# A change to a kernel

A Trainium2 kernel in raw Bass. Each change is traced through the code before it is run; then its result is given, and at the end why.

## The inputs

From the reference program:

~~~python
D_MODEL = 1024
BATCH = 1
SEQ = 512
DEPTH = 1
CHUNK = 64
MIX_WIDTH = D_MODEL
A_HEADS = 8
A_KV_HEADS = 2
A_HEAD_DIM = 64
A_WIDTH = A_HEADS * A_HEAD_DIM
WINDOW = 128
WINDOW_CHUNKS = max(1, round(WINDOW / CHUNK))
B_HEADS = 4
B_KEY_DIM = 128
B_VAL_DIM = 128
B_WIDTH = B_HEADS * B_VAL_DIM
ROPE_BASE = 10000.0
GN_EPS = 1e-5
REL_BUCKETS = 32
REL_MAX_DIST = 128
N_GROUPS = 4
EXPERTS_PER_GROUP = 4
N_EXPERTS = N_GROUPS * EXPERTS_PER_GROUP
TOP_K_IN_GROUP = 2
D_EXPERT = 512
RMS_EPS = 1e-6
IN_SPLITS = [A_WIDTH, A_KV_HEADS * A_HEAD_DIM, A_KV_HEADS * A_HEAD_DIM,
             B_HEADS * B_KEY_DIM, B_HEADS * B_KEY_DIM, B_WIDTH, B_WIDTH]
IN_COLS = sum(IN_SPLITS)
kernel_name = "hymba_swa_sink_retention_hier_moe"
_drawn_inputs = setup_inputs
def setup_inputs(seed: int = 0) -> dict:
    key = jax.random.key(seed)
    ks = jax.random.split(key, 17)
    f = jnp.float32
    nrm = lambda k, shape, s: jax.random.normal(k, shape, f) * s
    return {
        "x": nrm(ks[0], (BATCH, SEQ, D_MODEL), 1.0),
        "norm1_g": 1.0 + nrm(ks[1], (DEPTH, D_MODEL), 0.01),
        "w_in": nrm(ks[2], (DEPTH, D_MODEL, IN_COLS), D_MODEL ** -0.5),
        "attn_sinks": nrm(ks[3], (DEPTH, A_HEADS), 0.5),
        "rel_bias": nrm(ks[4], (REL_BUCKETS, A_HEADS), 0.5),
        "ret_gn_g": 1.0 + nrm(ks[5], (DEPTH, B_WIDTH), 0.01),
        "w_out": nrm(ks[6], (DEPTH, MIX_WIDTH, D_MODEL), MIX_WIDTH ** -0.5),
        "norm2_g": 1.0 + nrm(ks[7], (DEPTH, D_MODEL), 0.01),
        "router_group_w": nrm(ks[8], (DEPTH, D_MODEL, N_GROUPS), D_MODEL ** -0.5),
        "router_group_b": nrm(ks[9], (DEPTH, N_GROUPS), 0.01),
        "router_expert_w": nrm(ks[10], (DEPTH, D_MODEL, N_EXPERTS), D_MODEL ** -0.5),
        "router_expert_b": nrm(ks[11], (DEPTH, N_EXPERTS), 0.01),
        "w_gate": nrm(ks[12], (DEPTH, N_EXPERTS, D_MODEL, D_EXPERT), D_MODEL ** -0.5),
        "w_up": nrm(ks[13], (DEPTH, N_EXPERTS, D_MODEL, D_EXPERT), D_MODEL ** -0.5),
        "w_down": nrm(ks[14], (DEPTH, N_EXPERTS, D_EXPERT, D_MODEL), D_EXPERT ** -0.5),
        "final_norm_g": 1.0 + nrm(ks[15], (D_MODEL,), 0.01),
    }
def setup_inputs(seed=0):
    import zlib
    import numpy as np
    out = dict(_drawn_inputs(seed))
    spreads = {}
    factors = {'norm1_g': 3.044,
     'attn_sinks': 64.0,
     'ret_gn_g': 5.344,
     'norm2_g': 4.455,
     'router_group_b': 36.768,
     'router_expert_b': 16.765,
     'final_norm_g': 32.846}
    for name, (base, spread) in spreads.items():
        noise = np.random.default_rng([zlib.crc32(name.encode()), seed]).standard_normal(out[name].shape)
        drawn = base * np.exp(spread * noise) if base else spread * noise
        out[name] = __import__('jax').numpy.asarray(drawn.astype(out[name].dtype))
    for name, factor in factors.items():
        out[name] = (out[name] * factor).astype(out[name].dtype)
    return out
~~~

## The kernel

This version passes the check below. Parts that the changes do not touch are left out, as marked.

~~~python
from contextlib import ExitStack
import math
import numpy as np
import concourse.bass as bass
from concourse import mybir
P = 128
ALU = mybir.AluOpType
ACT = mybir.ActivationFunctionType
F32 = mybir.dt.float32
F32R = mybir.dt.float32r
I32 = mybir.dt.int32
BF16 = mybir.dt.bfloat16
AX_X = mybir.AxisListType.X
D = 1024
S = 512
T = S // P
KD = D // P
# ... lines 18 to 21 left out
E = N_GROUPS * PER_GROUP
# ... lines 23 to 30 left out
GRAN = 2048
SEG = 512
NA, NB, NO = 3, 8, 4
N1 = NA + NB + NO
RING1, RING2, SPLIT = 4, 12, 3
# ... lines 36 to 42 stand in the diff
C_UPPER, C_COS, C_DECAY, C_BUCKET, C_END = 340, 468, 980, 2004, 2324
O_QA, O_KA, O_VA = 8192, 10240, 10752
# ... lines 45 to 49 left out
O_GAIN = 26624
# ... lines 51 to 82 left out
def used_value(g):
    return tile_value(g, T - 1) if g < N1 else 4 * N1 + (g - N1 + 1)
# ... lines 85 to 88 left out
def build(nc, x, norm1_g, w_in, attn_sinks, rel_bias, ret_gn_g, w_out, norm2_g, rg_w, rg_b, re_w, re_b,
          w_gate, w_up, w_down, final_g, table, out):
    ctx = ExitStack()
    with ctx:
        cursor = [(nc.sbuf_base + 63) // 64 * 64]
        def sb(name, width, dt=F32):
            t = nc.alloc_sbuf_tensor_at(name, [P, width], dt, offset=cursor[0])
            start = cursor[0]
            cursor[0] += (width * 4 + 31) // 32 * 32
            return t, start
        def sem(name):
            return ctx.enter_context(nc.semaphore(name))
        def dram(name, shape, dt):
            return nc.dram_tensor(name, shape, dt, kind="Internal").ap()
        hi_ring, _ = sb("hi_ring", SPLIT * GRAN, F32R)
        lo_ring, _ = sb("lo_ring", SPLIT * GRAN, F32R)
        act_hi, at_hi = sb("act_hi", 4096, F32R)
        act_lo, at_lo = sb("act_lo", 4096, F32R)
        res, _ = sb("res", T * D)
        keep, _ = sb("keep", C_KEEP)
        arena, _ = sb("arena", ARENA)
        sinks, _ = sb("sinks", 8)
        stat, _ = sb("stat", 48)
        norm_tmp, _ = sb("norm_tmp", 36)
        rbias, _ = sb("rbias", N_LOGITS)
        rw, _ = sb("rw", KD * N_LOGITS)
        meta_out, _ = sb("meta_out", T * 2 * 4, I32)
        slot_idx, _ = sb("slot_idx", 2 * T, I32)
# ... lines 117 to 123 stand in the diff
        silu_g = nc.alloc_sbuf_tensor_at("silu_g", [P, F], F32, offset=at_hi + 3584 * 4)
        hid = nc.alloc_sbuf_tensor_at("hid", [P, F], F32, offset=at_lo + 3584 * 4)
        ps = ctx.enter_context(nc.psum_tensor("ps", [P, 8, 512], F32))
        def region(o, n):
            return arena[:, o:o + n]
        ident = keep[:, C_IDENT:C_IDENT + P]
# ... lines 130 to 161 left out
        gain_cols = over[:, T * N_LOGITS:T * N_LOGITS + 2 * KD].bitcast(F32)
        gain1_col, gain2_col = gain_cols[:, 0:KD], gain_cols[:, KD:2 * KD]
        h2_buf = [region(O_XG, D), region(O_XG + D, D)]
        gain2 = region(O_GAIN, D)
# ... lines 166 to 171 stand in the diff
        tokens = stat[:, 24:24 + 2 * T]
# ... lines 173 to 178 stand in the diff
        joined = [region(10 * GRAN + i * D, D) for i in range(2)]
        res_t = res[:, :].rearrange("p (t d) -> p t d", t=T)
        ht_hi = act_hi[:, :].rearrange("p (k s) -> p k s", k=KD)
        ht_lo = act_lo[:, :].rearrange("p (k s) -> p k s", k=KD)
        xt = [(act_hi[:, b * D:(b + 1) * D].rearrange("p (k s) -> p k s", k=KD),
# ... lines 184 to 198 left out
        records = act_lo[:, 3584:4096].rearrange("p (t k e f) -> p k t e f", t=T, k=2, f=4)
        bn_raw = norm_tmp[:, 0:T * 6].rearrange("p (t c) -> p t c", t=T)
        bn_mv = norm_tmp[:, 24:24 + T * 2].rearrange("p (t c) -> p t c", t=T)
        gn_r = norm_tmp[:, 32:32 + T]
# ... lines 203 to 208 stand in the diff
        out_v = out.rearrange("b (t p) d -> t p (b d)", p=P)
# ... lines 210 to 217 stand in the diff
        rw_scaled = sem("rw_scaled")
        sinks_in, cos_in, rel_in, bias_in = sem("sinks_in"), sem("cos_in"), sem("rel_in"), sem("bias_in")
        gain_rows_in, gains_turned, gains_set = sem("gain_rows_in"), sem("gains_turned"), sem("gains_set")
        gain_in, keep_in, ident_in = sem("gain_in"), sem("keep_in"), sem("ident_in")
        w1_in = [sem(f"w1_in{s}") for s in range(RING1)]
        w2_in = [sem(f"w2_in{s}") for s in range(RING2)]
        hi_done, lo_done, mm_done = sem("hi_done"), sem("lo_done"), sem("mm_done")
# ... lines 225 to 245 left out
        sent_set, sent_out, meta_set, meta_sent = (
            sem(n) for n in ("sent_set", "sent_out", "meta_set", "meta_sent"))
# ... lines 248 to 253 stand in the diff
        down_ready = sem("down_ready")
        y_in = [sem(f"y_in{t}") for t in range(T)]
# ... lines 256 to 260 left out
        idx_ready, x3_ready, pool_passed = sem("idx_ready"), sem("x3_ready"), sem("pool_passed")
        unit_passed = sem("unit_passed")
        over_set, ov_w, ov_info, ov_rows, ov_sent, ov_pe, ov_act, ov_dve = (
            sem(n) for n in ("over_set", "ov_w", "ov_info", "ov_rows", "ov_sent", "ov_pe", "ov_act", "ov_dve"))
# ... lines 265 to 267 left out
        def long_lists(eng, unit, first=None, after=None, otherwise=None):
            eng.wait_ge(over_set, 1)
            total = eng.value_load(over[0:1, 2 * UNITS:2 * UNITS + 1], min_val=0, max_val=UNITS)
            with eng.If(total > 0):
# ... lines 272 to 275 left out
                with eng.Fori(0, S // P - 1) as r:
                    with eng.Fori(0, E) as e:
                        flag = eng.value_load(over[0:1, bass.ds(r * E + e, 1)], min_val=0, max_val=1)
                        with eng.If(flag > 0):
# ... lines 280 to 282 left out
                            eng.sem_inc(unit_passed, 1)
# ... lines 284 to 288 left out
        def raw(slot):
            return arena[:, slot * GRAN:(slot + 1) * GRAN]
# ... lines 291 to 308 left out
        def as_chunks(ap, n=SEG):
            return ap.rearrange("p (k n) -> p k n", n=n)
        block = ctx.enter_context(nc.Block())
        @block.sync
        def _(sp):
            def load_x(t):
                sp.dma_start(res_t[:, t, :], x_v[t]).then_inc(x_in[t], 16)
            def load1(g):
                if g >= RING1:
                    sp.wait_ge(lo_done, split_value(g - RING1))
# ... lines 319 to 343 left out
                sp.dma_start(dst, src).then_inc(w1_in[slot1(g)], 16)
            load_x(0)
            sp.dma_start(ident, table[:, C_IDENT:C_IDENT + P]).then_inc(ident_in, 16)
# ... lines 347 to 351 left out
            sp.dma_start(keep[:, P:C_KEEP], table[:, P:C_KEEP]).then_inc(keep_in, 16)
            for g in range(2, N1):
                load1(g)
            def load_expert(kind, e, half, slot):
                w = {"g": w_gate_v, "u": w_up_v}
# ... lines 357 to 363 stand in the diff
                return (-1, 0, 1, 0, 1, 2)[s // 2]
            for n in range(RING2):
                kind, e = ("g", 0) if n < 2 else (kind_of(n), expert_shift(n))
                if n < RING1:
                    sp.wait_ge(lo_done, split_value(N1 - RING1 + (n - N1) % RING1))
                elif n == RING1:
                    sp.wait_ge(m_turned, T)
                    sp.wait_ge(m_lo, T)
                elif n == O_P // GRAN:
                    sp.wait_ge(lg_ready, 2 * T)
                if n == RING2 - 4:
                    sp.wait_ge(rows_in[0], 16)
                if n in (RING1 + 1, RING1 + 3):
                    sp.wait_ge(h2_out[(n - RING1) // 2], 16)
                load_expert(kind, e, n % 2, n)
            with sp.Fori(1, E // 2 - 1) as q:
                for s in range(RING2):
                    sp.wait_ge(lo_done, q * RING2 + (split_value(N1 + s + RING2) - 2 * RING2))
                    load_expert(kind_of(s), q * 2 + expert_shift(s), s % 2, s)
            for s in range(RING2):
                sp.wait_ge(lo_done, split_value(N1 + N2 - 2 * RING2 + s))
                if s < 6:
                    load_expert(kind_of(s), E - 2 + expert_shift(s), s % 2, s)
                else:
                    kind, e = (("u", E - 1), ("d", E - 2), ("d", E - 1))[(s - 6) // 2]
                    load_expert(kind, e, s % 2, s)
# ... lines 390 to 397 stand in the diff
                for t in range(T):
                    for k in range(2):
                        sp.dma_start(raw(t)[:, k * D:(k + 1) * D],
                                     y_dram[k * S + t * P:k * S + (t + 1) * P, :]).then_inc(y_in[t], 16)
            long_lists(sp, load_unit, after=load_rows)
            for t in range(T):
                sp.wait_ge(o_final, t + 1)
                sp.dma_start(out_v[t], res_t[:, t, :]).then_inc(out_sent, 16)
            sp.wait_ge(out_sent, 16 * T)
        @block.gpsimd
        def _(pool):
            for i, g in enumerate((norm1_g, norm2_g)):
                pool.dma_start(gain_rows[KD * i:KD * (i + 1), :], bass.AP(g.tensor, 0, [[P, KD], [1, P]])).then_inc(gain_rows_in, 16)
            pool.dma_start(bucket[0:REL_BUCKETS, :], table[0:REL_BUCKETS, C_BUCKET:C_END]).then_inc(rel_in, 16)
            pool.dma_start(rel_w[0:REL_BUCKETS, :], rel_bias).then_inc(rel_in, 16)
            nc.gpsimd.memset(sentinel, NO_ROW).then_inc(sent_set, 1)
            nc.gpsimd.iota(meta_rec[:, :, :, 0], [[P, T], [0, 2]], base=0, channel_multiplier=1).then_inc(meta_set, 1)
            nc.gpsimd.iota(meta_rec[:, :, :, 1], [[P, T], [S, 2]], base=0, channel_multiplier=1).then_inc(meta_set, 1)
# ... lines 416 to 422 left out
            pool.dma_start(sinks[:, :], bass.AP(attn_sinks.tensor, 0, [[0, P], [1, 8]])).then_inc(sinks_in, 16)
# ... lines 424 to 426 left out
            pool.dma_start(gn_g, bass.AP(ret_gn_g.tensor, 0, [[0, P], [1, 512]])).then_inc(cos_in, 16)
            pool.wait_ge(rel_out, 16)
            pool.dma_start(skew_dram, bass.AP(rel_dram.tensor, 0, [[0, P], [1, A_HEADS * REL_LEN]])).then_inc(skew_out, 16)
# ... lines 430 to 433 left out
            pool.dma_start(rbias[:, 0:N_GROUPS], bass.AP(rg_b.tensor, 0, [[0, P], [1, N_GROUPS]])).then_inc(rbias_in, 16)
            pool.dma_start(rbias[:, N_GROUPS:], bass.AP(re_b.tensor, 0, [[0, P], [1, E]])).then_inc(rbias_in, 16)
# ... lines 436 to 442 left out
            pool.dma_start(gain2, bass.AP(norm2_g.tensor, 0, [[0, P], [1, D]])).then_inc(gain_in, 16)
            def index_records(i, t0, t1):
                pool.wait_ge(hot_ready, i)
                for f in range(2):
                    nc.gpsimd.tensor_tensor(records[:, :, t0:t1, :, f], pair_tiles[:, :, t0:t1, :],
                                            index_tiles[:, :, t0:t1, f:f + 1].to_broadcast([P, 2, t1 - t0, E]),
                                            ALU.mult).then_inc(index_ready, 1)
            for t in range(T - 1):
                pool.wait_ge(h2_ready, t + 1)
                pool.dma_start(h2_dram[t * P:(t + 1) * P, :], h2_buf[t % 2]).then_inc(h2_out[t % 2], 16)
            index_records(1, 0, EARLY)
            pool.wait_ge(h2_ready, T)
# ... lines 455 to 467 stand in the diff
                with pool.If(more > 1):
                    with pool.If(more > 2):
                        move(P)
                    with pool.Else():
                        move(3 * QUARTER)
                with pool.Else():
                    with pool.If(more > 0):
                        move(2 * QUARTER)
# ... lines 476 to 487 stand in the diff
                    y[0:n, :], None, bounds_check=last_row, oob_is_err=False).then_inc(y_sent[b], 16))
            def scatter(b, e):
                pool.wait_ge(y_scaled, e * 2 + 2)
                pool.sem_inc(pool_passed, 1)
# ... lines 492 to 499 stand in the diff
                nc.gpsimd.tensor_copy(row_info[:, 4 * b:4 * b + 3], meta[:, bass.ds(e * 4, 3)]).then_inc(info_ready, 1)
                pool.wait_ge(info_ready, e + 1)
                if not last:
                    scatter(b, e)
            pool.wait_ge(x_turned, 2)
            pool.wait_ge(rows_in[0], 16)
# ... lines 506 to 509 left out
            with pool.Fori(1, E // 2 - 2) as q:
                for b in range(2):
# ... lines 512 to 517 stand in the diff
                pool.wait_ge(ov_info, c * 16 + 16)
                pool.sem_inc(pool_passed, 1)
                pool.indirect_dma_start(x_rows[0], None, h2_dram, bass.IndirectOffsetOnAxis(ap=ov_row[:, 0:1], axis=0),
                                        bounds_check=last_token, oob_is_err=False).then_inc(ov_rows, 16)
                pool.wait_ge(ov_act, c * 4 + 4)
                pool.sem_inc(pool_passed, 1)
# ... lines 524 to 526 left out
            def write_records():
                pool.wait_ge(last_joined, 2)
                pool.sem_inc(pool_passed, 1)
# ... lines 530 to 540 left out
            def add_slabs():
                for b in range(2):
                    pool.wait_ge(y_sent[b], 16 * (E // 2 - 1))
                for k in range(2):
                    for t in range(T):
                        if k:
                            pool.wait_ge(y_in[t], 16)
                        pool.dma_start(res_t[:, t, :], y_dram[k * S + t * P:k * S + (t + 1) * P, :],
                                       accum_op=ALU.add).then_inc(y_in[t], 16)
            long_lists(pool, traffic_unit, first=write_records, otherwise=add_slabs)
        @block.scalar
        def _(act):
            def split_piece(g, piece):
                if piece == 0:
                    if g < N1:
                        act.wait_ge(w1_in[slot1(g)], w1_value(g))
                    else:
                        act.wait_ge(w2_in[g - N1], 16)
                    if g >= SPLIT:
                        act.wait_ge(mm_done, used_value(g - SPLIT))
                if g == 0 and piece == 0:
                    act.wait_ge(gains_set, 1)
                src, dst, _ = piece_views(g, piece)
# ... lines 564 to 661 left out
            for g, t in STEPS:
# ... lines 663 to 676 left out
                if g in VG_LAST:
                    pair = VG_LAST.index(g)
                    act.wait_ge(mm_done, tile_value(g, t))
# ... lines 680 to 723 left out
            nc.scalar.activation(stat[:, 47:48], eps[:, 0:1], ACT.Silu)
            def split(n, n12, uses):
# ... lines 726 to 747 stand in the diff
                                             ACT.Copy).then_inc(hid_hi, 1)
                    if c == 4:
                        act.wait_ge(mm_done, e * PER_E + used_value(N1 + 5))
                        nc.scalar.activation(silu_g[:, :], ps[:, 0, :], ACT.Silu).then_inc(silu_ready, 1)
                if last_two:
                    return
                if not first:
                    act.wait_ge(y_sent[b], e * 8 - 8 * b)
                act.wait_ge(info_ready, e + 1)
                for a in range(2):
                    if a == 0:
                        act.wait_ge(down_ready, e + 1)
                    else:
                        act.wait_ge(mm_done, e * PER_E + used_value(N1 + 7))
                    nc.scalar.activation(y_buf[b][:, a * 512:(a + 1) * 512], ps[:, 2 + a, :], ACT.Copy,
                                         scale=row_info[:, 4 * b + 2:4 * b + 3].bitcast(F32)).then_inc(y_scaled, 1)
            split(2, 2, 16)
            for a in range(2):
                act.wait_ge(x_turned, a + 1)
                nc.scalar.activation(xt[0][0][:, 4 * a:4 * a + 4, :],
                                     ps[:, 4 + a, :].rearrange("p (k s) -> p k s", k=4), ACT.Copy).then_inc(x_hi, 1)
            split(3, 3, 16)
            act.wait_ge(over_set, 1)
            act.wait_ge(mm_done, used_value(N1 + 1))
# ... lines 772 to 780 left out
            nc.scalar.activation(last_t[0], ps[:, 6, :].rearrange("p (k s) -> p k s", k=KF), ACT.Copy).then_inc(hid_hi, 1)
            split(N2 - 1, RING2 - 1, 16 * (E // 2))
            for i in range(2):
# ... lines 784 to 786 left out
                for a in range(2):
                    if a == 0:
                        act.wait_ge(down_ready, E - 1 + i)
                    else:
                        act.wait_ge(mm_done, used_value(N1 + N2 - 3 + 2 * i))
# ... lines 792 to 813 left out
        def _(dve):
            steps = [0]
            def step_done(ins):
                steps[0] += 1
                ins.then_inc(dve_step, 1)
                dve.wait_ge(dve_step, steps[0])
# ... lines 820 to 834 left out
            def row_lo(dst, bank, src_hi, ready, wait, done):
                dve.wait_ge(ready, wait)
                nc.vector.tensor_tensor(dst, ps[:, bank, :].rearrange("p (k s) -> p k s", k=4),
# ... lines 838 to 843 stand in the diff
            def turned_lo(t, b):
                row_lo(ht_lo[:, 4 * b:4 * b + 4, t * P:(t + 1) * P], 4 + t, ht_hi[:, 4 * b:4 * b + 4, t * P:(t + 1) * P],
# ... lines 846 to 848 left out
            nc.vector.tensor_copy(gain_cols, ps[:, 7, 0:2 * KD]).then_inc(gains_set, 1)
# ... lines 850 to 875 left out
            def softmax_logits(u):
# ... lines 877 to 893 left out
                nc.vector.tensor_tensor(sink_d[kv], sinks[:, heads], top, ALU.add).then_inc(logit_ready, 1)
# ... lines 895 to 908 left out
            def rotate(n):
                t = n % T
                v = ps[:, t, :].rearrange("p (h a c) -> p h a c", a=2, c=B_DIM // 2)
                own = rot[n % 2 if n < T else 0]
# ... lines 913 to 1021 left out
            def find_ranks(t0, t1, ahead):
                last = t1 == T
# ... lines 1024 to 1033 left out
            for g, t in STEPS:
# ... lines 1035 to 1058 left out
                if g in VG_LAST:
                    pair = VG_LAST.index(g)
                    if pair:
                        dve.wait_ge(silu_done, pair * T + t + 1)
                        nc.vector.tensor_tensor(gb[:, t, :], gb[:, t, :], gn_g[:, 256 * pair:256 * pair + 256],
                                                ALU.mult).then_inc(g_ready, 1)
                if k == SILU_SLOT + 1:
                    dve.wait_ge(silu_done, T)
                    nc.vector.tensor_tensor(gb, gb, gn_g[:, 0:256].unsqueeze(1).to_broadcast([P, T, 256]),
                                            ALU.mult).then_inc(g_ready, T)
# ... lines 1069 to 1081 left out
                if g in (N1 - 3, N1 - 1):
                    cols = (g - N1 + 3) // 2
                    dve.wait_ge(mm_done, tile_value(g, t))
                    v = res_t[:, t, cols * 512:cols * 512 + 512]
                    nc.vector.tensor_tensor(v, v, ps[:, t, :], ALU.add).then_inc(x2_ready, 1)
# ... lines 1087 to 1091 left out
                    gate(0, EARLY)
            def split(n, n12):
# ... lines 1094 to 1102 stand in the diff
            gate(EARLY, T)
            mark(1)
            find_ranks(EARLY, T, ps[:, 2, 0:(T - EARLY) * E])
            for t in range(EARLY, T):
                mark(t)
# ... lines 1108 to 1113 stand in the diff
            diff_tiles = top_diff.rearrange("p (t g j) -> p t g j", t=T, g=N_GROUPS)
            step_done(nc.vector.tensor_tensor(diff_tiles, diff_tiles, lg[:, :, 1:, :], ALU.mult))
# ... lines 1116 to 1121 stand in the diff
                step_done(nc.vector.scalar_tensor_tensor(quarters, count, float(QUARTER * i), quarters,
                                                         ALU.is_gt, ALU.add))
# ... lines 1124 to 1130 left out
            step_done(nc.vector.tensor_tensor(weight_lo, weight_flat, weight_hi.bitcast(F32), ALU.subtract))
            for f, part in ((2, weight_hi), (3, weight_lo)):
                nc.vector.tensor_tensor(records[:, :, :, :, f], pair_tiles,
# ... lines 1134 to 1140 stand in the diff
                                    .unsqueeze(2), AX_X, ALU.add).then_inc(info_made, 1)
            step_done(nc.vector.tensor_tensor(picked, pair_hot, slot_base.unsqueeze(1).to_broadcast([P, 2, T * E]),
                                              ALU.mult))
# ... lines 1144 to 1157 left out
            while shift < UNITS:
                a, b = flags[cur], flags[1 - cur]
                nc.vector.tensor_copy(b[:, 0:shift], a[:, 0:shift])
# ... lines 1161 to 1182 stand in the diff
            split(N2 - 2, RING2 - 2)
            row_lo(last_t[1], 6, last_t[0], hid_hi, E, hid_lo)
# ... lines 1185 to 1195 left out
            for i in range(2):
                for t in range(T):
                    c = i * T + t
                    nc.vector.tensor_scalar(tokens[:, c:c + 1], meta[:, 4 * (E - 2 + i):4 * (E - 2 + i) + 1], -float(t * P),
                                            None, ALU.add).then_inc(tokens_set, 1)
# ... lines 1201 to 1206 left out
            def gate_unit(r, e, c):
                dve.wait_ge(ov_act, c * 4 + 2)
                nc.vector.tensor_tensor(hid[:, :], silu_g[:, :], ps[:, 1, :], ALU.mult).then_inc(ov_dve, 1)
            def norm_out(t, rows=None):
# ... lines 1211 to 1214 left out
                if t == 0:
                    dve.wait_ge(gain_in, 32)
# ... lines 1217 to 1223 left out
            def join_last():
                last_rows_lo(1)
                dve.wait_ge(last_lo, 4)
                for i in range(2):
                    y_hi, y_lo = (v.bitcast(F32) for v in last_y[i])
                    nc.vector.tensor_tensor(joined[i], y_hi, y_lo, ALU.add).then_inc(last_joined, 1)
            def finish():
                for t in range(T + 1):
                    if t < T:
                        v = res_t[:, t, :]
                        dve.wait_ge(y_in[t], 32)
                        nc.vector.tensor_tensor(v, v, raw(t)[:, 0:D], ALU.add).then_inc(y_added, 1)
# ... lines 1236 to 1255 left out
        def _(pe):
# ... lines 1257 to 1260 left out
            def turn(bank, blocks):
                for i, blk in enumerate(blocks):
                    ins = nc.tensor.transpose(ps[:, bank, i * P:(i + 1) * P], blk, ident)
                return ins
            def keep_clock(n, bank):
                w = hi(N1)
                for _ in range(n):
                    nc.tensor.matmul(ps[:, bank, :], w[:, 0:P], w[:, 0:SEG], start=True, stop=True)
# ... lines 1269 to 1354 left out
            def turn_rot(n):
# ... lines 1356 to 1362 left out
                own = rot[n % 2 if n < T else 0]
# ... lines 1364 to 1507 left out
            keep_clock(1, 0)
            pe.wait_ge(index_ready, 4)
            for t in range(EARLY, T):
# ... lines 1511 to 1523 stand in the diff
                    ins = triple(ps[:, bank, :], acts[0][:, k0 + k, :], acts[1][:, k0 + k, :],
                                 as_chunks(hi(N1 + n12))[:, k, :], as_chunks(lo(N1 + n12))[:, k, :],
                                 start and k == 0, stop and k == 3)
                ins.then_inc(mm_done, 1)
            def down_half(bank, acts, half, n, n12):
# ... lines 1529 to 1536 left out
                ins.then_inc(mm_done, 1)
            def turn_hid():
                turn(6, [hid[:, i * P:(i + 1) * P] for i in range(4)]).then_inc(hid_turned, 1)
            def step(b, e, first=False, last_two=False):
                n = e * PER_E + 2
                def at(c):
                    return n + c, (2 + PER_E * b + c) % RING2
# ... lines 1544 to 1552 stand in the diff
                if not first:
                    pe.wait_ge(hid_lo, e)
                turn_hid()
                product(0, xt[1 - b], 4, *at(3), False, True)
                if last_two:
                    product(1, xt[1 - b], 0, *at(4), True, False)
                    product(1, xt[1 - b], 4, *at(5), False, True)
                pe.wait_ge(hid_lo, e + 1)
                if not first:
                    pe.wait_ge(y_scaled, e * 2)
                c = 6 if last_two else 4
                down_half(2, hid_t, 0, *at(c))
                if last_two:
                    pe.wait_ge(hid_ready, e + 2)
                    turn_hid()
                down_half(2, hid_t, 1, *at(c + 1))
                if last_two:
                    pe.wait_ge(hid_lo, e + 2)
                    down_half(4, last_t, 0, *at(8))
# ... lines 1572 to 1578 stand in the diff
            ins.then_inc(weights_made, 1)
            pe.wait_ge(x_lo, 1)
            product(0, xt[0], 0, 0, 0, True, False)
            pe.wait_ge(x_lo, 2)
# ... lines 1583 to 1585 left out
            with pe.Fori(1, E // 2 - 1) as q:
                for b in range(2):
                    step(b, q * 2 + b)
            step(0, E - 2, last_two=True)
# ... lines 1590 to 1596 stand in the diff
                for i in range(2):
                    for k in range(KD):
                        ins = nc.tensor.matmul(ps[:, i, :], ov_xt[:, k, :], as_chunks(raw(2 * i + k // 4))[:, k % 4, :],
# ... lines 1600 to 1602 left out
                turn(6, [hid[:, i * P:(i + 1) * P] for i in range(4)]).then_inc(ov_pe, 1)
# ... lines 1604 to 1646 left out
    half = B_DIM // 2
# ... lines 1648 to 1675 left out
        args.append(nc.dram_tensor(name, a.shape, mybir.dt.from_np(a.dtype), kind="ExternalInput").ap())
# ... lines 1677 to 1680 left out
~~~

## The check

Each version is built for the chip and then run in the instruction-level simulator with its race detector on. The run must end, and the outputs must be finite and agree with the reference within bounds. A version can fail by a data race, a semaphore race, a deadlock, NaN or inf, wrong values, a read of memory that it has not written, or a refusal by the build. The simulator fills memory that was never written with NaN and refuses most reads of bytes that still belong to an earlier tile. The race detector takes semaphore waits and drains, with what follows from them, as order. Queue order serves between TensorE's matmuls and transposes, except in the row-tile case below; on another engine it does not order a compute instruction's write after an earlier compute instruction's read, whatever the distance. It also counts as data races, when nothing orders them, two engines on one PSUM bank and 32-partition quadrant, reads included; two matmuls from different row tiles of one tiling mode into one bank and quadrant; and two Pool instructions in which different Q7 cores both read or both write the same 16 partitions, the cores being counted from each operand's start partition. A wait on an engine's compute instruction covers its earlier compute instructions. Most reads of SBUF or PSUM bytes last written under another tensor's name are refused, padding included.

## Change 1, to the kernel above

~~~diff
--- before.py
+++ after.py
@@ -36,7 +36,9 @@
 PER_E = 6
 N2 = PER_E * E
 UNITS = (S // P - 1) * E
-QUARTER = P // 4
+QUADS = 4
+QUARTER = P // QUADS
+PIECE = D // QUADS
 START_FILL = (2, 4, 5)
 NO_ROW = 4096
 C_IDENT, C_ORDER, C_SLOT, C_DESC, C_KEEP = 0, 128, 256, 320, 340
@@ -117,7 +119,7 @@
         meta, _ = sb("meta", E * 4, I32)
         count_w, _ = sb("count_w", P)
         over, _ = sb("over", 2 * UNITS + 1, I32)
-        gather_idx, _ = sb("gather_idx", 2, I32)
+        gather_idx, _ = sb("gather_idx", 2 * QUADS, I32)
         row_info, _ = sb("row_info", 2 * 4, I32)
         y_buf = [nc.alloc_sbuf_tensor_at("y0", [P, D], F32, offset=at_hi + 2560 * 4),
                  nc.alloc_sbuf_tensor_at("y1", [P, D], F32, offset=at_lo + 2560 * 4)]
@@ -166,6 +168,9 @@
         x2t = [region(O_P, D).rearrange("p (k s) -> p k s", k=KD),
                region(O_PT, D).rearrange("p (k s) -> p k s", k=KD)]
         x_rows = h2_buf
+        x_pieces = [v.rearrange("p (j f k) -> p k j f", j=QUADS, k=KD) for v in x_rows]
+        x_cols = x_rows[0].rearrange("s (p k) -> s k p", k=KD)
+        x_raw = gain2
         sentinel = region(O_MIX, 256).bitcast(I32)
         upper = region(O_MIX + 256, P)
         zeros = region(O_MIX + 3 * D, 512)
@@ -173,6 +178,9 @@
         half_sq, half_mean = stat[:, 28:28 + T], stat[:, 32:32 + T]
         index_kt = norm_tmp[:, 0:4 * T].rearrange("p (c f) -> p c f", f=2)
         lg = over[:, 0:T * N_LOGITS].bitcast(F32).rearrange("p (t g j) -> p t g j", t=T, j=PER_GROUP)
+        piece_idx, piece_base = rw[:, 0:E * QUADS].bitcast(I32), stat[:, 46:47]
+        list_f = norm_tmp[:, 16:16 + E]
+        quad_v = piece_idx[:, :].rearrange("p (e j) -> p e j", j=QUADS)
         pick = [v[:, F:2 * F].rearrange("p (t s) -> p t s", t=T) for v in (act_hi, act_lo)]
         last_t = (act_hi[:, 0:F].rearrange("p (k s) -> p k s", k=KF), act_lo[:, 0:F].rearrange("p (k s) -> p k s", k=KF))
         last_y = [(act_hi[:, o:o + D], act_lo[:, o:o + D]) for o in (D, 2560)]
@@ -203,6 +211,7 @@
         rel_dram = dram("rel_dram", (A_HEADS, REL_LEN), F32)
         skew_dram = dram("skew_dram", (P, A_HEADS * REL_LEN), F32)
         h2_dram = dram("h2_dram", (S, D), F32)
+        h2_pieces = h2_dram.rearrange("s (q c) -> (s q) c", q=QUADS)
         y_dram = dram("y_dram", (2 * S, D), F32)
         meta_dram = dram("meta_dram", (S * E, 4), I32)
         x_v = x.rearrange("b (t p) d -> t p (b d)", p=P)
@@ -210,8 +219,8 @@
         w_in_v = w_in.rearrange("a (k p) n -> p (a k) n", p=P)
         w_out_v = w_out.rearrange("a (k p) n -> p (a k) n", p=P)
         w_out_heads = w_out.rearrange("a (k p) n -> p (a k) n", p=A_DIM)
-        w_gate_v = w_gate.rearrange("a e (k p) n -> (a e) p k n", p=P)
-        w_up_v = w_up.rearrange("a e (k p) n -> (a e) p k n", p=P)
+        w_gate_v = w_gate.rearrange("a e (p h k) n -> (a e) p h (k n)", h=2, p=P)
+        w_up_v = w_up.rearrange("a e (p h k) n -> (a e) p h (k n)", h=2, p=P)
         w_down_v = w_down.rearrange("a e (k p) n -> (a e) p k n", p=P)
         x_in = [sem(f"x_in{t}") for t in range(T)]
         rw_in, rbias_in = sem("rw_in"), sem("rbias_in")
@@ -248,6 +257,8 @@
         rows_in = [sem("rows_in0"), sem("rows_in1")]
         y_sent = [sem("y_sent0"), sem("y_sent1")]
         x_turned, x_hi, x_lo = sem("x_turned"), sem("x_hi"), sem("x_lo")
+        rows_turned, list_copied, quads_made, quads_ready, base_set = (
+            sem(n) for n in ("rows_turned", "list_copied", "quads_made", "quads_ready", "base_set"))
         silu_ready, hid_ready, hid_turned, hid_hi, hid_lo = (
             sem(n) for n in ("silu_ready", "hid_ready", "hid_turned", "hid_hi", "hid_lo"))
         info_ready, y_scaled = sem("info_ready"), sem("y_scaled")
@@ -357,7 +368,7 @@
                 if kind == "d":
                     sp.dma_start(as_chunks(raw(slot), 2 * SEG), w_down_v[e][:, 2 * half:2 * half + 2, :]).then_inc(w2_in[slot], 16)
                 else:
-                    sp.dma_start(as_chunks(raw(slot)), w[kind][e][:, 4 * half:4 * half + 4, :]).then_inc(w2_in[slot], 16)
+                    sp.dma_start(raw(slot), w[kind][e][:, half, :]).then_inc(w2_in[slot], 16)
             def kind_of(s):
                 return ("d", "u", "g")[(s // 2) % 3]
             def expert_shift(s):
@@ -390,8 +401,8 @@
             def load_unit(r, e, c):
                 for half in range(2):
                     for i, w in enumerate((w_gate_v, w_up_v)):
-                        sp.dma_start(as_chunks(raw(2 * i + half)), w[bass.ds(e, 1), :, 4 * half:4 * half + 4, :]
-                                     .rearrange("e p k n -> (e p) k n")).then_inc(ov_w, 16)
+                        sp.dma_start(raw(2 * i + half), w[bass.ds(e, 1), :, half, :]
+                                     .rearrange("e p n -> (e p) n")).then_inc(ov_w, 16)
                     sp.dma_start(as_chunks(raw(4 + half), 2 * SEG), w_down_v[bass.ds(e, 1), :, 2 * half:2 * half + 2, :]
                                  .rearrange("e p k n -> (e p) k n")).then_inc(ov_w, 16)
             def load_rows():
@@ -455,13 +466,21 @@
             pool.dma_start(h2_dram[(T - 1) * P:, :], h2_buf[(T - 1) % 2]).then_inc(h2_out[(T - 1) % 2], 16)
             index_records(2, EARLY, T)
             last_token, last_row = pool.to_reg(S - 1), pool.to_reg(2 * S - 1)
+            last_piece = pool.to_reg(QUADS * S - 1)
             for b in range(2):
                 pool.wait_ge(h2_out[b], 16 * T // 2)
             pool.wait_ge(lists_ready, 1)
-            for b in range(2):
-                pool.indirect_dma_start(x_rows[b], None, h2_dram, bass.IndirectOffsetOnAxis(ap=meta[:, 4 * b:4 * b + 1], axis=0),
-                                        bounds_check=last_token, oob_is_err=False).then_inc(rows_in[b], 16)
-            pool.dma_start(gain2, bass.AP(final_g.tensor, 0, [[0, P], [1, D]])).then_inc(gain_in, 16)
+            pool.indirect_dma_start(x_rows[0], None, h2_dram, bass.IndirectOffsetOnAxis(ap=meta[:, 0:1], axis=0),
+                                    bounds_check=last_token, oob_is_err=False).then_inc(rows_in[0], 16)
+            def gather_pieces(b, idx, n):
+                for j in range(n):
+                    pool.indirect_dma_start(x_rows[b][:, j * PIECE:(j + 1) * PIECE], None, h2_pieces,
+                                            bass.IndirectOffsetOnAxis(ap=idx[:, j:j + 1], axis=0),
+                                            bounds_check=last_piece, oob_is_err=False).then_inc(rows_in[b], 16)
+                if n < QUADS:
+                    pool.sem_inc(rows_in[b], 16 * (QUADS - n))
+            pool.wait_ge(quads_ready, 1)
+            gather_pieces(1, piece_idx[:, QUADS:2 * QUADS], QUADS)
             pool.wait_ge(info_made, 1)
             def by_length(e, move):
                 more = pool.value_load(meta[0:1, bass.ds(e * 4 + 3, 1)], min_val=0, max_val=3)
@@ -476,12 +495,11 @@
                     with pool.Else():
                         move(QUARTER)
             def gather(b, e):
-                nc.gpsimd.tensor_copy(gather_idx[:, b:b + 1], meta[:, bass.ds(e * 4, 1)]).then_inc(idx_ready, 1)
+                idx = gather_idx[:, QUADS * b:QUADS * b + QUADS]
+                nc.gpsimd.tensor_copy(idx, piece_idx[:, bass.ds(e * QUADS, QUADS)]).then_inc(idx_ready, 1)
                 pool.wait_ge(idx_ready, e - 1)
                 pool.sem_inc(pool_passed, 1)
-                by_length(e, lambda n: pool.indirect_dma_start(
-                    x_rows[b][0:n, :], None, h2_dram, bass.IndirectOffsetOnAxis(ap=gather_idx[0:n, b:b + 1], axis=0),
-                    bounds_check=last_token, oob_is_err=False).then_inc(rows_in[b], 16))
+                by_length(e, lambda n: gather_pieces(b, idx, n // QUARTER))
             def send_rows(b, e, y):
                 by_length(e, lambda n: pool.indirect_dma_start(
                     y_dram, bass.IndirectOffsetOnAxis(ap=row_info[0:n, 4 * b + 1:4 * b + 2], axis=0),
@@ -492,8 +510,8 @@
                 send_rows(b, e, y_buf[b])
             def traffic(b, e, gather_next, reuse, last=False):
                 if gather_next:
-                    pool.wait_ge(x_turned, e * 2 + 4)
-                    pool.wait_ge(rows_in[1 - b], e * 8 + (16 + 8 * b))
+                    pool.wait_ge(rows_turned, e + 1)
+                    pool.wait_ge(rows_in[1 - b], e * 32 + (64 - 16 * b))
                     gather(1 - b, e + 3)
                 if reuse:
                     pool.wait_ge(y_sent[b], e * 8 - 8 * b)
@@ -512,6 +530,8 @@
                     traffic(b, q * 2 + b, True, True)
             for e in range(E - 4, E):
                 traffic(e % 2, e, e + 3 < E, True, last=(e >= E - 2))
+            pool.wait_ge(x_lo, E + 1)
+            pool.dma_start(gain2, bass.AP(final_g.tensor, 0, [[0, P], [1, D]])).then_inc(gain_in, 16)
             def traffic_unit(r, e, c):
                 pool.dma_start(ov_row, bass.AP(meta_dram.tensor, r * (P * E * 4) + e * 4 + P * E * 4,
                                                [[E * 4, P], [1, 4]])).then_inc(ov_info, 16)
@@ -726,22 +746,17 @@
                 act.wait_ge(w2_in[n12], uses)
                 act.wait_ge(mm_done, n + (used_value(N1 - SPLIT + n12 + RING2) - n12 - RING2))
                 nc.scalar.activation(hi(N1 + n12), raw(n12), ACT.Copy).then_inc(hi_done, 1)
-            def rows_hi(e1):
-                for b in range(2):
-                    act.wait_ge(x_turned, e1 * 2 + b + 1)
-                    nc.scalar.activation(x_part(e1, 0)[:, 4 * b:4 * b + 4, :],
-                                         ps[:, 4 + b, :].rearrange("p (k s) -> p k s", k=4), ACT.Copy).then_inc(x_hi, 1)
+            def rows_hi(b, e):
+                act.wait_ge(rows_turned, e)
+                nc.scalar.activation(act_hi[:, b * D:(b + 1) * D], x_raw, ACT.Copy).then_inc(x_hi, 1)
             def step(b, e, q, first=False, last_two=False):
                 n = e * PER_E + 4
+                if not first or b:
+                    act.wait_ge(mm_done, e * PER_E + (used_value(N1 + 3) - PER_E))
+                rows_hi(1 - b, e + 1)
                 for c in range(PER_E):
                     n12 = (4 + PER_E * b + c) % RING2
                     split(n + c, n12, q * 16 + 16 * (1 + (4 + PER_E * b + c) // RING2))
-                    if c == 0:
-                        for a in range(2):
-                            act.wait_ge(x_turned, e * 2 + 3 + a)
-                            nc.scalar.activation(xt[1 - b][0][:, 4 * a:4 * a + 4, :],
-                                                 ps[:, 4 + a, :].rearrange("p (k s) -> p k s", k=4),
-                                                 ACT.Copy).then_inc(x_hi, 1)
                     if c == 2:
                         act.wait_ge(hid_turned, e + 1)
                         nc.scalar.activation(hid_t[0], ps[:, 6, :].rearrange("p (k s) -> p k s", k=KF),
@@ -838,6 +853,8 @@
                                         src_hi.bitcast(F32), ALU.subtract).then_inc(done, 1)
             nc.vector.memset(eps[:, 0:1], RMS_EPS).then_inc(eps_set, 1)
             nc.vector.memset(eps[:, 1:2], GN_EPS).then_inc(eps_set, 1)
+            for q in range(QUADS):
+                nc.vector.memset(piece_base[q * QUARTER:(q + 1) * QUARTER, :], float(QUADS * NO_ROW + q)).then_inc(base_set, 1)
             def norm1(t):
                 inv_rms(t)
                 nc.vector.tensor_scalar(h_buf[t], res_t[:, t, :], rms[:, t:t + 1], None, ALU.mult).then_inc(h_ready, 1)
@@ -1094,9 +1111,17 @@
                 dve.wait_ge(hi_done, n + (split_value(N1 + n12 + RING2) - n12 - RING2))
                 nc.vector.tensor_tensor(lo(N1 + n12), raw(n12), hi(N1 + n12).bitcast(F32),
                                         ALU.subtract).then_inc(lo_done, 1)
-            def rows_lo(b, wait):
+            def first_rows_lo():
                 for a in range(2):
-                    row_lo(xt[b][1][:, 4 * a:4 * a + 4, :], 4 + a, xt[b][0][:, 4 * a:4 * a + 4, :], x_hi, wait + a, x_lo)
+                    row_lo(xt[0][1][:, 4 * a:4 * a + 4, :], 4 + a, xt[0][0][:, 4 * a:4 * a + 4, :], x_hi, 1 + a, x_lo)
+            def rows_lo(b, e):
+                dve.wait_ge(x_hi, e + 2)
+                nc.vector.tensor_tensor(act_lo[:, b * D:(b + 1) * D], x_raw, act_hi[:, b * D:(b + 1) * D].bitcast(F32),
+                                        ALU.subtract).then_inc(x_lo, 1)
+            def turn_rows(b, wait):
+                dve.wait_ge(rows_in[b], wait)
+                nc.vector.transpose(x_raw.rearrange("p (k j r) -> p k j r", k=KD, j=QUADS), x_pieces[b]
+                                    ).then_inc(rows_turned, 1)
             find_ranks(0, EARLY, ps[:, 1, 0:EARLY * E])
             mark(0)
             norm2(T - 1)
@@ -1108,6 +1133,7 @@
             dve.wait_ge(lists_made, 1)
             nc.vector.tensor_scalar(meta_v[:, :, 0:2], ps[:, 7, 0:2 * E].rearrange("p (e f) -> p e f", f=2), float(NO_ROW),
                                     None, ALU.add).then_inc(lists_ready, 1)
+            nc.vector.tensor_copy(list_f, ps[:, 7, 0:2 * E].rearrange("p (e f) -> p e f", f=2)[:, :, 0]).then_inc(list_copied, 1)
             step_done(nc.vector.tensor_reduce(g_top, lg[:, :, 0, :], AX_X, ALU.max))
             nc.vector.tensor_tensor(g_exp, lg[:, :, 0, :], g_top.unsqueeze(2).to_broadcast([P, T, 4]), ALU.subtract)
             step_done(nc.vector.tensor_tensor(top_diff, pair_hot[:, 1, :], pair_hot[:, 0, :], ALU.subtract))
@@ -1116,6 +1142,10 @@
             nc.vector.tensor_reduce(ratio, top_diff.rearrange("p (t e) -> p t e", t=T), AX_X, ALU.add).then_inc(gate_d, 1)
             for piece in range(4):
                 split_piece(N1 + 1, piece)
+            dve.wait_ge(quads_made, 1)
+            dve.wait_ge(base_set, QUADS)
+            nc.vector.tensor_scalar(quad_v, ps[:, 6, 0:QUADS * E].rearrange("p (j e) -> p e j", e=E), float(QUADS),
+                                    piece_base[:, 0:1], ALU.mult, ALU.add).then_inc(quads_ready, 1)
             step_done(nc.vector.tensor_copy(count, ps[:, 2, (T - EARLY) * E:(T - EARLY + 1) * E]))
             step_done(nc.vector.tensor_scalar(quarters, count, float(QUARTER), None, ALU.is_gt))
             for i in (2, 3):
@@ -1134,7 +1164,7 @@
                                         part.bitcast(F32).rearrange("p (k t) -> p k t", k=2).unsqueeze(3)
                                         .to_broadcast([P, 2, T, E]),
                                         ALU.mult).then_inc(weights_set, 1)
-            rows_lo(0, 1)
+            first_rows_lo()
             split(2, 2)
             dve.wait_ge(weights_made, 1)
             nc.vector.tensor_reduce(meta_v[:, :, 2:3].bitcast(F32), ps[:, 3, 0:2 * E].rearrange("p (e f) -> p e f", f=2)
@@ -1161,22 +1191,24 @@
                 step_done(nc.vector.tensor_tensor(b[:, shift:], a[:, shift:], a[:, 0:UNITS - shift], ALU.add))
                 shift, cur = 2 * shift, 1 - cur
             nc.vector.tensor_copy(over[:, UNITS + 1:2 * UNITS + 1], flags[cur]).then_inc(over_set, 1)
-            def step(b, e):
+            def step(b, e, last=False):
+                rows_lo(1 - b, e + 1)
                 for c in range(PER_E):
                     split(e * PER_E + 4 + c, (4 + PER_E * b + c) % RING2)
-                    if c == 0:
-                        rows_lo(1 - b, e * 2 + 3)
+                    if c == 3 and not last:
+                        turn_rows(b, e * 32 + (80 + 16 * b))
                     if c == 1:
                         dve.wait_ge(silu_ready, e + 1)
                         dve.wait_ge(mm_done, e * PER_E + used_value(N1 + 3))
                         nc.vector.tensor_tensor(hid[:, :], silu_g[:, :], ps[:, 1, :], ALU.mult).then_inc(hid_ready, 1)
                     if c == 2:
                         row_lo(hid_t[1], 6, hid_t[0], hid_hi, e + 1, hid_lo)
+            turn_rows(1, 16 * QUADS)
             split(3, 3)
             with dve.Fori(0, E // 2 - 1) as q:
                 for b in range(2):
                     step(b, q * 2 + b)
-            step(0, E - 2)
+            step(0, E - 2, last=True)
             dve.wait_ge(silu_ready, E)
             dve.wait_ge(mm_done, used_value(N1 + N2 - 5))
             nc.vector.tensor_tensor(hid[:, :], silu_g[:, :], ps[:, 1, :], ALU.mult).then_inc(hid_ready, 1)
@@ -1511,13 +1543,14 @@
                 pe.wait_ge(onehot_ready, t + 1)
                 ins = list_fields(7, 0, t, False, t == T - 1)
             ins.then_inc(lists_made, 1)
-            keep_clock(21, 0)
-            def turn_rows(b, in_wait, bank_wait):
-                pe.wait_ge(rows_in[b], in_wait)
-                pe.wait_ge(x_lo, bank_wait)
-                for a in range(2):
-                    turn(4 + a, [x_rows[b][:, (4 * a + i) * P:(4 * a + i + 1) * P] for i in range(4)]
-                         ).then_inc(x_turned, 1)
+            pe.wait_ge(list_copied, 1)
+            for j in range(QUADS):
+                own = slice(j * QUARTER, (j + 1) * QUARTER)
+                for q in range(QUADS):
+                    ins = nc.tensor.matmul(ps[q * QUARTER:(q + 1) * QUARTER, 6, j * E:(j + 1) * E], ident[own, own],
+                                           list_f[own, :], start=True, stop=True)
+            ins.then_inc(quads_made, 1)
+            keep_clock(6, 0)
             def product(bank, acts, k0, n, n12, start, stop):
                 pe.wait_ge(lo_done, n + (split_value(N1 + n12 + RING2) - n12 - RING2))
                 for k in range(4):
@@ -1544,9 +1577,8 @@
                 if not first:
                     pe.wait_ge(hid_ready, e)
                 product(1, xt[b], 0, *at(0), True, False)
-                turn_rows(1 - b, e * 8 + (16 + 8 * b), e * 2 + 2)
                 product(1, xt[b], 4, *at(1), False, True)
-                pe.wait_ge(x_lo, e * 2 + 4)
+                pe.wait_ge(x_lo, e + 3)
                 pe.wait_ge(silu_ready, e + 1)
                 product(0, xt[1 - b], 0, *at(2), True, False)
                 pe.wait_ge(hid_ready, e + 1)
@@ -1572,7 +1604,7 @@
                     down_half(4, last_t, 1, *at(9))
             pe.wait_ge(rows_in[0], 16)
             for a in range(2):
-                turn(4 + a, [x_rows[0][:, (4 * a + i) * P:(4 * a + i + 1) * P] for i in range(4)]).then_inc(x_turned, 1)
+                turn(4 + a, [x_cols[:, 4 * a + i, :] for i in range(4)]).then_inc(x_turned, 1)
             pe.wait_ge(weights_set, 2)
             for t in range(T):
                 ins = list_fields(3, 2, t, t == 0, t == T - 1)
@@ -1590,7 +1622,7 @@
             def multiply_unit(r, e, c):
                 pe.wait_ge(ov_rows, c * 16 + 16)
                 for a in range(2):
-                    ins = turn(4 + a, [x_rows[0][:, (4 * a + i) * P:(4 * a + i + 1) * P] for i in range(4)])
+                    ins = turn(4 + a, [x_cols[:, 4 * a + i, :] for i in range(4)])
                 ins.then_inc(ov_pe, 1)
                 pe.wait_ge(ov_act, c * 4 + 1)
                 pe.wait_ge(ov_w, c * 96 + 96)
~~~

### Trace

1. Hunks in order.
- Constants: `QUADS = 4`, `QUARTER = 32`, `PIECE = 256`.
- `gather_idx` widens from 2 to 8 int32.
- Views: `x_pieces`, `x_cols` on `x_rows`; `x_raw` aliases `gain2`.
- Views: `piece_idx` on `rw[:, 0:64]`, `piece_base` on `stat[:, 46:47]`, `list_f` on `norm_tmp[:, 16:32]`, `quad_v`.
- `h2_pieces`: `h2_dram` as [2048, 256].
- `w_gate_v`, `w_up_v` become `(p h k)` rows; `load_expert` and `load_unit` follow.
- Five new semaphores.
- Pool: expert 0 gathered whole, the others in up to four pieces on `rows_in`; `traffic` waits change; the `final_g` load into `gain2` moves behind `x_lo >= 17`.
- ScalarE: `rows_hi` copies `x_raw` into `act_hi`; the copies from banks 4 and 5 in `step` go.
- VectorE: four memsets of `piece_base`, `list_f` copy from bank 7, `quad_v` from bank 6, `rows_lo`, `turn_rows` (32×32 transpose into `x_raw`).
- TensorE: 16 matmuls into bank 6, `keep_clock(21, 0)` becomes 6, `turn_rows` removed, `x_lo` wait changed, `x_cols` as transpose inputs.

2. The 16 new matmuls. The line is `matmul(ps[q*32:(q+1)*32, 6, j*16:(j+1)*16], ident[own, own], list_f[own, :], start=True, stop=True)` with `own = slice(j*32, (j+1)*32)`. Both operands start at partition 32j and have K = 32, M = 32, N = 16. The Trainium skill, "TensorE: Matmul & The Clock Gate", states that the row of the tile position comes from the partition where the operands start in SBUF and the column from the partition where the output starts in PSUM, at 0, 32, 64 or 96. All 16 positions are legal values.
- j=0: row tile 0; q=0..3 write quadrants 0..3 of bank 6, columns 0:16.
- j=1: row tile 32; quadrants 0..3 of bank 6, columns 16:32.
- j=2: row tile 64, columns 32:48.
- j=3: row tile 96, columns 48:64.

Do two row tiles write one bank and quadrant unordered? Matmul (j=0, q=0) and matmul (j=1, q=0) both write bank 6, partitions 0–31, in the same 32×32 tiling mode. The only wait is `pe.wait_ge(list_copied, 1)` before the loop, and the only increment is `ins.then_inc(quads_made, 1)` after the last matmul. Nothing stands between the j trips. The Trainium skill, "PSUM — Partial Sum Buffer", states that different row tiles cannot access one bank at the same time, that software has to synchronise them, and that a different address in the same bank and quadrant still collides. The check gives no queue order across row tiles and counts exactly this pair. Disjoint columns do not save it: this is a data race, met at the fifth matmul on every schedule.

3. The `start=True` flags in that loop. Each clears the written-bits of its quadrant of bank 6 but leaves data, and nothing accumulates; the values out[m, e] = `list_f[32j+m, e]` would be right.

4. Bank 7 and `list_f`. The copy follows `dve.wait_ge(lists_made, 1)` and reads bank 7 on the same engine as the `meta_v` line. `norm_tmp[:, 16:32]` overlaps the tail of `bn_raw` and `bn_mv`, not `index_kt` (columns 0:16). The last readers of `bn_raw` and `bn_mv` are in lines left out. The earlier users of bank 6 are left out too.

5. Index values. `meta` column 0 is bank 7 plus `NO_ROW`, so `list_f` holds token − 4096 for a filled slot. `quad_v` = 4·(token − 4096) + (16384 + q) = 4·token + q, the row of `h2_pieces` for piece q. Token 511, q=3 gives 2047 = `last_piece`. An empty slot with value 0 gives 16384 + q, out of bounds and skipped. All values lie below 2^24, so they are exact. The read waits on `quads_made >= 1` and `base_set >= 4`; the memsets start at partitions 0, 32, 64, 96. The pointer scalar is fp32 in SBUF with one PSUM tensor input, which is legal. The last reader of `rw` is left out.

6. Layout. Partition 32q + r, column block j of `x_rows[b]` holds token (slot 32j + r), features 256q + 8f + k under `"p (j f k) -> p k j f"` with f = 32. The 32×32 block transpose puts it at partition 32q + f, column (k, j, r). With p = 32q + f the feature is 8p + k. The weights `(p h k)` give row 8p + 4h + k', with chunk k' of half h matching k = 4h + k'. `x_cols` `"s (p k) -> s k p"` uses the same 8p + k for expert 0 and the overflow unit. The permutation agrees on both sides.

7. `rows_in` counts. Buffer 0: expert 0 adds 16, then experts 2, 4, … add 64 each, short lists being topped up by `sem_inc(16*(QUADS - n))`. Buffer 1: experts 1, 3, … add 64 each.
- VectorE `turn_rows(b, e*32 + 80 + 16b)` turns expert e+2: e=0 needs 80, e=1 needs 128, e=12 needs 464 = 16 + 7·64, e=13 needs 512 = 8·64. All are full counts.
- Pool `traffic` waits `rows_in[1-b] >= e*32 + 64 - 16b`: e=0 needs 64, e=1 needs 80, e=12 needs 448 = 7·64 on buffer 1. Also full counts.
- `rows_turned >= e+1` means expert e+1, in buffer 1−b, is turned before expert e+3 overwrites it.
- The older waits `rows_in[0] >= 16` are met by expert 0 alone while the gather of expert 2 sits behind `x_turned >= 2` and the Pool's own wait; lines 506 to 509, which issue it, are left out.

8. Reuse of `x_raw`. `rows_turned` reaches e after expert e. `rows_hi(1-b, e+1)` waits for e+1 and takes `x_hi` to e+3; `rows_lo(1-b, e+1)` waits for `x_hi >= e+3`. So the next transpose, at c == 3 of step e, follows ScalarE's read through that wait. Its order after VectorE's own read in `rows_lo` is another matter: queue order does not give it. At c == 1 VectorE waits `silu_ready >= e+1`, which ScalarE raises in step e−1, and `mm_done >= 6e + used_value(N1+3)` = 6e + 64, the product `at(1)` that precedes `pe.wait_ge(x_lo, e+3)`. The split at c == 3 waits on `hi_done` for n = 6e+7; the ScalarE split n waits for product n − 3 = 6e+4, which is `at(2)`, issued after `pe.wait_ge(x_lo, e + 3)`. That chain orders the transpose after `rows_lo`, given `split_value` as named; its body is left out.

9. Final gain. `x_lo` counts 2 + 15 = 17 after expert 15, so `pool.wait_ge(x_lo, E + 1)` is met after the last read of `x_raw`. Later `x_lo` increments, if any, are not in the printed lines.

10. Removed waits. The TensorE `turn_rows` took its `rows_in` and bank waits along with the bank 4 and 5 traffic. The overwrite of `act_hi[:, (1-b)*D:]` in step e now waits 6e + 58, the last product of expert e−1 on that buffer. Short lists leave stale finite rows in column blocks that `send_rows` does not send.

11. Weighing. The counts, the layout and the reuse of `x_raw` close on printed lines. The row-tile conflict in bank 6 is certain, needs no particular schedule, and comes before the expert loop. No printed operand breaks a build rule. The forecast is a data race between the j=0 and j=1 matmuls on bank 6, quadrant 0.

Verdict before the run: it fails with a data race (chance of passing: 6 in 100).

### Result

The version failed with a data race.

~~~text
PsumBankConflict: PSUM bank conflict (core 0): PE WRITE(ps) and the earlier PE WRITE(ps) both use PSUM bank 6, partitions 0-31, and nothing orders them: the earlier instruction is PE instruction #1115 and engine PE is only synchronized with PE instructions through #1114. PSUM collision: two Tensor Engine matmuls from different row tiles (stationary operands at SBUF partitions 0 and 32, tiling mode 32x32) write the same PSUM bank quadrant (partitions 0-31 and 0-31) without ordering. The PE array runs different row tiles of one tiling mode concurrently; on trn2 this is NRT error 1004 (PSUM_COLLISION) at 4 or more fp32 columns per matmul and silently wrong sums at 1-2 columns.
Prior Instruction I-4212 :  PE Matmult wait:S[list_copied]>=1 out=[dt.float32@ps_set+3072:[[4096, 32], [1, 16]]] in=[dt.float32@norm_tmp_58_set+16:[[36, 32], [1, 16]], dt.float32@keep_54_set:[[340, 32], [1, 32]]] start_tensor_calc=True stop_tensor_calc=True tile_size=(32, 32) tile_position=(0, 0) 
Current Instruction I-4216 :  PE Matmult out=[dt.float32@ps_set+3088:[[4096, 32], [1, 16]]] in=[dt.float32@norm_tmp_58_set+1168:[[36, 32], [1, 16]], dt.float32@keep_54_set+10912:[[340, 32], [1, 32]]] start_tensor_calc=True stop_tensor_calc=True tile_size=(32, 32) tile_position=(32, 0) 
~~~

## Trying a fix

Trace step 2 found this. The message pairs I-4212, tile_position (0, 0), with I-4216, tile_position (32, 0), on bank 6, partitions 0-31. `ident[own, own]` and `list_f[own, :]` set it off. Contracting all 128 partitions for every `j` leaves one row tile and keeps each quadrant's output.

~~~diff
--- before.py
+++ after.py
@@ -1548,6 +1548,6 @@
                 own = slice(j * QUARTER, (j + 1) * QUARTER)
                 for q in range(QUADS):
-                    ins = nc.tensor.matmul(ps[q * QUARTER:(q + 1) * QUARTER, 6, j * E:(j + 1) * E], ident[own, own],
-                                           list_f[own, :], start=True, stop=True)
+                    ins = nc.tensor.matmul(ps[q * QUARTER:(q + 1) * QUARTER, 6, j * E:(j + 1) * E], ident[:, own],
+                                           list_f, start=True, stop=True)
             ins.then_inc(quads_made, 1)
             keep_clock(6, 0)
~~~

Every matmul now starts its operands at partition 0 with K = 128, so only the column tile changes with `q`, and queue order serves. Column m of `ident[:, own]` selects row 32j + m, and the other products are zero because `list_f` is finite on all partitions. Remaining risks are faults that this one hid: the 32×32 transpose through four-dimensional views, left-out users of bank 6, `rw` and `norm_tmp`. These look smaller than the chance that the printed chain holds. Chance of passing: 77 in 100.

The patched version stopped with an error in the simulator.

~~~text
RuntimeError: Attempt to update semaphore #203 rows_in0 but it's being used by a software dma
~~~

### A second try, on top of the first

The first fault is gone, and one that it hid now shows: the run passed the bank 6 matmuls and stopped at an engine's update of `rows_in0`, semaphore #203. `gather_pieces` sets it off. `pool.indirect_dma_start` raises `rows_in[b]` by 16 a piece, and with `n < QUADS` the line `pool.sem_inc(rows_in[b], 16 * (QUADS - n))` raises the same semaphore from the Pool's own queue. The simulator refuses that on a semaphore that a software DMA uses. `rows_in1` has the same slip through the same line. The waits still need 64 per expert, so this repair supplies the top-up by DMA completions. Moving the missing pieces over the first `QUARTER` partitions does so: their indices belong to slots past the list's end, so they are out of bounds and write nothing.

~~~diff
--- before.py
+++ after.py
@@ -474,10 +474,9 @@
                                     bounds_check=last_token, oob_is_err=False).then_inc(rows_in[0], 16)
             def gather_pieces(b, idx, n):
-                for j in range(n):
-                    pool.indirect_dma_start(x_rows[b][:, j * PIECE:(j + 1) * PIECE], None, h2_pieces,
-                                            bass.IndirectOffsetOnAxis(ap=idx[:, j:j + 1], axis=0),
+                for j in range(QUADS):
+                    rows = P if j < n else QUARTER
+                    pool.indirect_dma_start(x_rows[b][0:rows, j * PIECE:(j + 1) * PIECE], None, h2_pieces,
+                                            bass.IndirectOffsetOnAxis(ap=idx[0:rows, j:j + 1], axis=0),
                                             bounds_check=last_piece, oob_is_err=False).then_inc(rows_in[b], 16)
-                if n < QUADS:
-                    pool.sem_inc(rows_in[b], 16 * (QUADS - n))
             pool.wait_ge(quads_ready, 1)
             gather_pieces(1, piece_idx[:, QUADS:2 * QUADS], QUADS)
~~~

Every gather now raises `rows_in[b]` by 16 four times through DMAs alone, so 80, 128 and the other waits stay full counts. An empty slot's index is 16384 + q, above `last_piece`, so a padding DMA only completes. The pieces fill disjoint columns. The risks are a later fault still hidden, in the 32×32 transpose or in left-out users of the reused columns, and a limit on DMAs outstanding on the Pool queue. They weigh less than the closed count. Chance of passing: 77 in 100.

The patched version passed the check.

The run confirms both patches together, in the simulator and not on a chip. They cure both faults. Every piece is now issued, the missing ones over 32 partitions. "Every gather now raises `rows_in[b]` by 16 four times" is too wide: expert 0's gather is one DMA that adds 16. That empty slots are out of bounds likely holds, but rests on the left-out `list_fields`.

## Why change 1 failed

The deciding rule comes from the Trainium skill, "PSUM — Partial Sum Buffer": different row tiles must not write one bank and quadrant at once, even at different columns, and software has to order them. Before the change these matmuls did not exist. A chip would likely be harmed too: the same page gives error 1004 from 4 fp32 columns per matmul, and these write 16 (not run on a chip).

The second fault has another rule, shown by the simulator's refusal: a semaphore that a software DMA raises is not to be updated by an engine's own `sem_inc`. The old `gather` kept to it, since each length issued one DMA that raised the semaphore by 16, so that no top-up was needed. A top-up on such a semaphore can come from completions of software DMAs on the same queue, not from an engine's own `sem_inc`. What a chip would do with the mixed updates was not run.

The trace in hindsight. Step 2 decided the first failure. Step 7 counted the `sem_inc` top-up rightly, but did not ask whether `rows_in` may take one, and so the trace missed the second fault. That fault came after the first in the run and showed only once the matmuls were mended. Steps 4, 5, 7, 8 and 9 rested partly on left-out lines: the earlier users of bank 6, `norm_tmp` and `rw`, the empty-slot value 0, the gather of expert 2, `split_value`, and later `x_lo` increments. Step 11 was therefore too wide in saying that the counts and the reuse of `x_raw` close on printed lines: by steps 7 and 8 they rest in part on the gather of expert 2 and on `split_value`, which are left out. The patched version ran to the end with the index values, the layout, the waits and the `x_raw` reuse of steps 5 to 10 unchanged, and the check found no fault in them.

To carry over. When a change adds matmuls whose operands are sliced at partitions 32, 64 or 96, list row tile, bank and quadrant for each one. Two row tiles of one tiling mode on one bank and quadrant need a wait or an explicit drain between them, separate banks or quadrants, or operands that start at one partition, as in the patch over all 128 partitions, so that one row tile is left; disjoint columns are not enough. For every new `sem_inc`, also look at what else raises that semaphore: a right count does not help if a software DMA uses it.
